# A change to a kernel

A Trainium2 kernel in raw Bass for eight cores. Each change is traced through the code before it is run; then its result is given, and at the end why.

## The inputs

From the reference program:

~~~python
D_MODEL = 1024
BATCH = 1
SEQ = 2048
DEPTH = 1
CHUNK = 64
Q_BLOCK = 128
CONV_WIDTH = 31
D_CONV = D_MODEL // 2
N_HEADS = 4
HEAD_DIM = 64
V_DIM = 2 * HEAD_DIM
D_ATTN = N_HEADS * V_DIM
D_QK = N_HEADS * 2 * HEAD_DIM
N_BRANCH = 2
EPS = 1e-6
IN_GROUPS = (2 * D_CONV, D_CONV, D_QK, D_QK, D_ATTN, D_ATTN, N_BRANCH * D_MODEL)
D_IN = 2 * D_CONV + D_CONV + 2 * D_QK + 2 * D_ATTN + N_BRANCH * D_MODEL
kernel_name = "hybrid_conformer_conv_diff_attn_gated_block"
_drawn_inputs = setup_inputs
def setup_inputs(seed: int = 0) -> dict:
    key = jax.random.key(seed)
    ks = jax.random.split(key, 17)
    n = jax.random.normal
    L = DEPTH
    return {
        "x": n(ks[0], (BATCH, SEQ, D_MODEL), jnp.float32),
        "w_in": n(ks[1], (L, D_MODEL, D_IN), jnp.float32) * D_MODEL ** -0.5,
        "conv_w": n(ks[2], (L, CONV_WIDTH, D_CONV), jnp.float32) * CONV_WIDTH ** -0.5,
        "conv_b": n(ks[3], (L, D_CONV), jnp.float32) * 0.01,
        "conv_ln_g": 1.0 + 0.05 * n(ks[4], (L, D_CONV), jnp.float32),
        "conv_ln_b": 0.01 * n(ks[5], (L, D_CONV), jnp.float32),
        "w_conv_proj": n(ks[6], (L, D_CONV, D_MODEL), jnp.float32) * D_CONV ** -0.5,
        "lambda_q1": 0.1 * n(ks[7], (L, HEAD_DIM), jnp.float32),
        "lambda_k1": 0.1 * n(ks[8], (L, HEAD_DIM), jnp.float32),
        "lambda_q2": 0.1 * n(ks[9], (L, HEAD_DIM), jnp.float32),
        "lambda_k2": 0.1 * n(ks[10], (L, HEAD_DIM), jnp.float32),
        "subln_g": 1.0 + 0.05 * n(ks[11], (L, V_DIM), jnp.float32),
        "w_attn_proj": n(ks[12], (L, D_ATTN, D_MODEL), jnp.float32) * D_ATTN ** -0.5,
        "w_out": n(ks[13], (L, D_MODEL, D_MODEL), jnp.float32) * D_MODEL ** -0.5,
        "norm_pre_g": 1.0 + 0.05 * n(ks[14], (L, D_MODEL), jnp.float32),
        "norm_post_g": 1.0 + 0.05 * n(ks[15], (L, D_MODEL), jnp.float32),
    }
def setup_inputs(seed=0):
    import zlib
    import numpy as np
    out = dict(_drawn_inputs(seed))
    spreads = {}
    factors = {'conv_b': 7.372,
     'conv_ln_b': 8.0,
     'lambda_k1': 21.696,
     'lambda_q2': 21.562,
     'lambda_k2': 40.224,
     'lambda_q1': 8.0}
    for name, (base, spread) in spreads.items():
        noise = np.random.default_rng([zlib.crc32(name.encode()), seed]).standard_normal(out[name].shape)
        drawn = base * np.exp(spread * noise) if base else spread * noise
        out[name] = __import__('jax').numpy.asarray(drawn.astype(out[name].dtype))
    for name, factor in factors.items():
        out[name] = (out[name] * factor).astype(out[name].dtype)
    return out
~~~

## The kernel

This version passes the check below. Parts that the changes do not touch are left out, as marked.

~~~python
import numpy as np
import concourse.bass as bass
from concourse import mybir
F32 = mybir.dt.float32
F32R = mybir.dt.float32r
ALU = mybir.AluOpType
ACT = mybir.ActivationFunctionType
CORES = 8
P = 128
SEQ = 2048
D_MODEL = 1024
D_CONV = 512
N_HEADS = 4
HEAD_DIM = 64
MAPS = 2
CHUNK = 64
TAPS = 31
PAD = TAPS - 1
# ... lines 19 to 21 left out
BANK = 512
BANKS = 8
KD = D_MODEL // P
CT = D_CONV // P
TILES = SEQ // P
OWN = 2
SEG = P + PAD
OWN_T = OWN * SEG
HALO_TILES = -(-OWN_T // P)
HALO_ROWS = -(-OWN_T // HALO_TILES)
STEPS = OWN * N_HEADS
Q_SCALE = HEAD_DIM ** -0.5
A_IN, B_IN, KEY, VALUE, Z_CONV, QUERY, Z_ATTN, GATE0, GATE1, GATE2, GATE3, CONV_OUT = range(12)
GROUPS = 12
CHUNKS = 4
CHUNK_COLS = 1024
LATE_CHUNKS = 4 + KD
GROUP_COLUMN = {A_IN: 0, B_IN: 512, Z_CONV: 1024, QUERY: 1536, KEY: 2048, VALUE: 2560, Z_ATTN: 3072,
                GATE0: 3584, GATE1: 4096, GATE2: 4608, GATE3: 5120}
# ... lines 41 to 46 stand in the diff
def step_tile(s):
    return STEP_ORDER[s][0]
def step_head(s):
    return STEP_ORDER[s][1]
def last_step(tile):
    return max(s for s in range(STEPS) if step_tile(s) == tile)
def key_blocks(s):
    return (step_tile(s) + 1) * SEQ // OWN // BANK
PAIR = 2
def pieces(s):
    return [(b, m) for b in range(key_blocks(s) // PAIR) for m in range(MAPS)]
FRONT = {2: 2, 3: 2, 4: 2, 5: 1, 6: 2, 7: 2}
TURNED = 2
COPIES_BETWEEN = (4, 5)
SEAM = TILES - 2
def map_parts(s):
    return sum(key_blocks(before) // PAIR for before in range(s + 1))
def scores_of(s):
    return [("s", s, *piece) for piece in pieces(s)] if s < STEPS else []
FIRST = [(("a", 0), 0), (("a", 1), 1), (("a", 2), 2), (("a", 3), 3), (("ssq",), 7), (("b", 0), 4), (("b", 1), 5),
         (("rstd",), 7), (("b", 2), 6), (("b", 3), 7)]
def middle_jobs():
    def tokens(t):
        return [("k", t), ("v", t), ("k_t", t)]
    def own(kind):
        return [(kind, i) for i in range(OWN)]
    jobs = [("zc", c) for c in range(CT)] + tokens(0) + own("q")
    jobs += tokens(1) + own("za") + own("g0")
    jobs += tokens(2) + own("g1") + own("g2")
    jobs += tokens(3) + own("g3")
    jobs += tokens(4) + tokens(5) + own("conv_t")
    jobs += tokens(6) + own("conv_back")
# ... lines 79 to 132 left out
class Memory:
    def __init__(self, nc):
        self.nc = nc
        self.base = (nc.sbuf_base + 63) // 64 * 64
    def at(self, name, offset, shape, dtype=F32):
        return self.nc.alloc_sbuf_tensor_at(name, shape, dtype, offset=self.base + offset)
KB = 1024
def build(nc, dram):
    from contextlib import ExitStack
    with ExitStack() as ctx:
        program(nc, ctx, dram)
def program(nc, ctx, dram):
    mem = Memory(nc)
    place = [0]
    def fixed(name, shape, dtype=F32):
        size = int(np.prod(shape[1:])) * 4
        tensor = mem.at(name, place[0], shape, dtype)
        place[0] += (size + 31) // 32 * 32
        return tensor
# ... lines 152 to 163 stand in the diff
    ln_rstd = fixed("ln_rstd", [P, OWN])
    halo_mean = fixed("halo_mean", [P, HALO_TILES])
    halo_rstd = fixed("halo_rstd", [P, HALO_TILES])
    own_mean = fixed("own_mean", [P, OWN])
    own_rstd = fixed("own_rstd", [P, OWN])
    ssq = fixed("ssq", [P, TILES])
    mean_sq = fixed("mean_sq", [P, TILES])
    rstd = fixed("rstd", [P, TILES])
    value_scale = fixed("value_scale", [P, TILES])
    minus_half = fixed("minus_half", [P, 4])
    lam = fixed("lam", [P, 10])
    row_max = fixed("row_max", [P, 2, 2, MAPS])
    neg_max = fixed("neg_max", [P, 2, MAPS])
    row_sum = fixed("row_sum", [P, STEPS, MAPS])
    coef = fixed("coef", [P, STEPS, 2])
    o_ssq = fixed("o_ssq", [P, STEPS])
    o_eps = fixed("o_eps", [P, STEPS])
    o_var = fixed("o_var", [P, STEPS])
    o_rstd = fixed("o_rstd", [P, STEPS])
# ... lines 183 to 192 left out
    own_hi = fixed("own_hi", [P, KD, OWN_T], F32R)
    own_lo = fixed("own_lo", [P, KD, OWN_T], F32R)
# ... lines 195 to 202 left out
    q_twice = mem.at("q_twice", ro + 18 * KB, [P, 2, MAPS, 2, HEAD_DIM])
# ... lines 204 to 208 left out
    assert mem.base + r0 + 64 * KB <= nc.sbuf_usable_end, (mem.base + r0 + 64 * KB, nc.sbuf_usable_end)
    keys = mem.at("keys", r1, [P, N_HEADS, MAPS, SEQ], F32R)
    values_at = r1 + 64 * KB
    values = mem.at("values", values_at, [P, TILES, D_CONV])
    kv_hi = [mem.at(f"kv_hi{n}", r0 + 32 * KB * n, [P, KD, BANK], F32R) for n in range(2)]
    kv_lo = [mem.at(f"kv_lo{n}", r0 + 32 * KB * n + 16 * KB, [P, KD, BANK], F32R) for n in range(2)]
    kv_raw = [mem.at(f"kv_raw{n}", r0 + 32 * KB * n + 16 * KB, [P, KD, BANK]) for n in range(2)]
    strip = [r1 + 8 * KB * n for n in range(2 * N_HEADS)]
    ring_at = [(strip[2 * u] + 4 * KB, strip[2 * u + 1] + 4 * KB) for u in range(4)] + [(extra_at, extra_at + 4 * KB)]
    w_hi = [mem.at(f"w_hi{u}", at[0], [P, CHUNK_COLS], F32R) for u, at in enumerate(ring_at)]
    w_lo = [mem.at(f"w_lo{u}", at[1], [P, CHUNK_COLS], F32R) for u, at in enumerate(ring_at)]
    w_raw = [mem.at(f"w_raw{u}", at[1], [P, CHUNK_COLS]) for u, at in enumerate(ring_at)]
    b_hi = [mem.at(f"b_hi{u}", strip[2 * u], [P, CHUNK_COLS], F32R) for u in range(CHUNKS)]
    b_lo = [mem.at(f"b_lo{u}", strip[2 * u + 1], [P, CHUNK_COLS], F32R) for u in range(CHUNKS)]
    b_raw = [mem.at(f"b_raw{u}", strip[2 * u + 1], [P, CHUNK_COLS]) for u in range(CHUNKS)]
    x_hi = [mem.at(f"x_hi{u}", rx + 8 * KB * u, [P, KD, P], F32R) for u in range(2)]
    x_lo = [mem.at(f"x_lo{u}", rx + 8 * KB * u + 4 * KB, [P, KD, P], F32R) for u in range(2)]
    x_raw = [mem.at(f"x_raw{u}", rx + 8 * KB * u + 4 * KB, [P, KD, P]) for u in range(2)]
# ... lines 227 to 234 stand in the diff
    gate_out_at = values_at + 12 * KB
    gate_piece = mem.at("gate_piece", gate_out_at, [P, OWN, BANK])
    place[0] = values_at + 16 * KB
    conv_in = fixed("conv_in", [P, CT, OWN_T])
    ln_rows = mem.at("ln_rows", values_at + 16 * KB, [P, OWN, D_CONV])
    conv_out_at = place[0]
    conv_out = fixed("conv_out", [P, CT, OWN * P])
    conv_lo = mem.at("conv_lo", conv_out_at, [P, CT, OWN * P], F32R)
    z_conv_at = place[0]
    z_conv = fixed("z_conv", [P, CT, OWN * P])
    conv_hi = mem.at("conv_hi", z_conv_at, [P, CT, OWN * P], F32R)
    rstd_cols = fixed("rstd_cols", [P, OWN_T])
    summed = fixed("summed", [P, HALO_TILES * HALO_ROWS])
    assert place[0] <= r0
    late_raw_at = [extra_at, extra_at + 4 * KB, rx + 8 * KB, rx + 12 * KB]
    late_raw = [mem.at(f"late_raw{u}", at, [P, CHUNK_COLS]) for u, at in enumerate(late_raw_at)]
    scores = mem.at("scores", r0, [P, 2, MAPS, SEQ])
    probs, probs_t = [], []
# ... lines 253 to 258 left out
    late_hi = [mem.at(f"late_hi{n}", at, [P, 2, D_MODEL], F32R) for n, at in enumerate(late_at)]
    late_lo = [mem.at(f"late_lo{n}", at + 8 * KB, [P, 2, D_MODEL], F32R) for n, at in enumerate(late_at)]
    attn_hi = mem.at("attn_hi", rx, [P, OWN, CT, P], F32R)
    attn_lo = mem.at("attn_lo", rx + 4 * KB, [P, OWN, CT, P], F32R)
    mixed_at = [q_parts_at, values_at + 24 * KB]
    mixed = [mem.at(f"mixed{i}", at, [P, D_MODEL]) for i, at in enumerate(mixed_at)]
    gate_back = mem.at("gate_back", distance_at, [P, OWN, D_MODEL])
    conv_back = mem.at("conv_back", r0 + 32 * KB, [P, OWN, D_MODEL])
    x_own = mem.at("x_own", values_at, [P, OWN, D_MODEL])
    post_g = mem.at("post_g", q_raw_at, [P, D_MODEL])
    mixed_parts_at = [r0 + 48 * KB, values_at + 8 * KB]
    mixed_hi = [mem.at(f"mixed_hi{i}", at, [P, KD, P], F32R) for i, at in enumerate(mixed_parts_at)]
    mixed_lo = [mem.at(f"mixed_lo{i}", at + 4 * KB, [P, KD, P], F32R) for i, at in enumerate(mixed_parts_at)]
    gained = mem.at("gained", values_at + 16 * KB, [P, OWN, D_MODEL])
    squares = mem.at("squares", late_raw_at[2], [P, OWN, 2, BANK])
    banks = ctx.enter_context(nc.psum_tensor("banks", [P, BANKS, BANK], F32))
    def sem(name):
        return ctx.enter_context(nc.semaphore(name))
    filled = [sem(f"filled{b}") for b in range(BANKS)]
# ... lines 278 to 284 stand in the diff
    w_loaded = [sem(f"w_loaded{u}") for u in range(RING)]
    w_hi_ready, w_lo_ready, w_used = sem("w_hi_ready"), sem("w_lo_ready"), sem("w_used")
    b_loaded = [sem(f"b_loaded{j}") for j in range(CHUNKS)]
    b_hi_ready, b_lo_ready = sem("b_hi_ready"), sem("b_lo_ready")
    kv_loaded = [[sem(f"kv_loaded{n}{j}") for j in range(CHUNKS)] for n in range(2)]
    kv_hi_ready = [sem(f"kv_hi_ready{n}") for n in range(2)]
    kv_lo_ready = [sem(f"kv_lo_ready{n}") for n in range(2)]
    rows_loaded = [sem("rows_loaded_early"), sem("rows_loaded_late0"), sem("rows_loaded_late1")]
    own_mean_ready, own_rstd_ready, diag_ready = sem("own_mean_ready"), sem("own_rstd_ready"), sem("diag_ready")
    ssq_ready, mean_sq_ready = sem("ssq_ready"), sem("mean_sq_ready")
    rstd_ready, value_scale_ready = sem("rstd_ready"), sem("value_scale_ready")
    b_sigmoid, conv_in_ready, conv_step, z_silu = sem("b_sigmoid"), sem("conv_in_ready"), sem("conv_step"), sem("z_silu")
    ln_step, ln_var_ready, ln_rstd_ready = sem("ln_step"), sem("ln_var_ready"), sem("ln_rstd_ready")
    conv_act, conv_hi_ready, conv_lo_ready = sem("conv_act"), sem("conv_hi_ready"), sem("conv_lo_ready")
    sub_gain_set, attn_gate_set = sem("sub_gain_set"), sem("attn_gate_set")
    gate_spilled = [sem(f"gate_spilled{n}") for n in range(4)]
    gate_c_loaded, conv_spilled = sem("gate_c_loaded"), sem("conv_spilled")
    lam_step, lam_exp = sem("lam_step"), sem("lam_exp")
    x_loaded = [sem("x_loaded0"), sem("x_loaded1")]
# ... lines 304 to 327 left out
        engine.wait_ge(drained[b], count)
    def drains(job):
        return drained[PLACE[job][0]]
    def wait_late_split(engine, chunk):
        mine = late_by_vector(chunk)
        engine.wait_ge(late_lo_vector if mine else late_lo_pool,
                       len([c for c in range(chunk + 1) if late_by_vector(c) == mine]))
    def wait_used(engine, n):
        group, j = STREAM[n // CHUNKS], n % CHUNKS
        if j == CHUNKS - 1:
            wait_filled(engine, LAST_JOB[group])
        else:
            engine.wait_ge(w_used, (CHUNKS - 1) * (n // CHUNKS) + j + 1)
    def own_cols(i):
        return slice(i * SEG + PAD, (i + 1) * SEG)
    def rows_slot(t):
        return 0 if t < EARLY_ROWS else 1 + (t - EARLY_ROWS) % 2
    def rows_tile(t):
        return rows_early if t < EARLY_ROWS else rows_late[(t - EARLY_ROWS) % 2]
# ... lines 347 to 362 stand in the diff
                if n >= RING:
                    wait_used(sp, n - RING)
                sp.dma_start(w_raw[n % RING][:, :], dram["w_early"][CHUNKS * group + j, :, :])\
                    .then_inc(w_loaded[n % RING], 16)
        def load_b(j):
            sp.dma_start(b_raw[j][:, :], dram["w_early"][CHUNKS * B_IN + j, :, :]).then_inc(b_loaded[j], 16)
        def load_kv(n, j):
            sp.dma_start(kv_raw[n][:, 2 * j:2 * j + 2, :].rearrange("p k c -> p (k c)"),
                         dram["w_early"][CHUNKS * (KEY, VALUE)[n] + j, :, :]).then_inc(kv_loaded[n][j], 16)
        def load_x(t):
            if t == 1:
                wait_filled(sp, ("rstd",))
                sp.wait_ge(lam_step, 2)
            elif t >= 2:
                wait_filled(sp, ("v", t - 2))
            sp.dma_start(x_raw[t % 2][:, :, :].rearrange("p k c -> p (k c)"), dram["x_cols"][t, :, :])\
                .then_inc(x_loaded[t % 2], 16)
        def load_rows(t):
            if t == 0:
                sp.wait_ge(summed_step, 2 * CHUNKS - 1)
                sp.wait_ge(own_lo_ready, KD)
            elif t < EARLY_ROWS:
                sp.wait_ge(ssq_ready, t)
            elif t < EARLY_ROWS + 2:
                wait_filled(sp, ("g3", OWN - 1))
            else:
                sp.wait_ge(ssq_ready, t - 1)
            sp.dma_start(rows_tile(t)[:, :], dram["x_rows"][t, :, :]).then_inc(rows_loaded[rows_slot(t)], 16)
        def spill_gates(n):
# ... lines 392 to 404 stand in the diff
            load_kv(0, j)
        load_rows(0)
        for j in range(CHUNKS):
            load_kv(1, j)
        load_x(1)
        load_rows(1)
        load_stream(QUERY)
        load_x(2)
        load_rows(2)
        load_stream(Z_ATTN)
        load_stream(GATE0, (0,))
        load_x(3)
        load_rows(3)
        load_stream(GATE0, (1, 2, 3))
        load_stream(GATE1)
        spill_gates(0)
        load_stream(GATE2, (0,))
        load_x(4)
        load_rows(4)
# ... lines 424 to 434 left out
        for n in range(2):
            sp.wait_ge(gate_spilled[n], 16)
            sp.dma_start(gate_c[:, :, n * BANK:(n + 1) * BANK], dram["gate_spill"][n]).then_inc(gate_c_loaded, 16)
        for t in range(6, TILES):
# ... lines 439 to 441 left out
            if t == 10:
# ... lines 443 to 445 left out
                sp.dma_start(dram["conv_spill"], gate_c[:, :, :]).then_inc(conv_spilled, 16)
        def load_late(n):
# ... lines 448 to 453 left out
            sp.dma_start(late_raw[n % LATE_SLOTS][:, :], dram["w_late"][n, :, :])\
# ... lines 455 to 458 left out
        sp.dma_start(post_g[:, :], dram["norm_post"].to_broadcast((P, D_MODEL))).then_inc(post_g_loaded, 16)
        for job in scores_of(STEPS - 1):
            wait_drained(sp, job)
        for n in range(2):
            sp.wait_ge(gate_spilled[2 + n], 16)
            sp.dma_start(gate_back[:, :, n * BANK:(n + 1) * BANK], dram["gate_spill"][2 + n])\
# ... lines 465 to 467 left out
        sp.dma_start(conv_back[:, :, :], dram["conv_spill"]).then_inc(conv_back_loaded, 16)
# ... lines 469 to 473 left out
        sp.dma_start(x_own[:, :, :], dram["own_rows"].rearrange("i p d -> p i d")).then_inc(x_own_loaded, 16)
        for i in range(OWN):
            for half in range(2):
                sp.wait_ge(y_ready, 2 * i + half + 1)
                cols = slice(half * BANK, (half + 1) * BANK)
                sp.dma_start(dram["y"][i, :, cols], gained[:, i, cols]).then_inc(y_stored, 16)
        sp.wait_ge(y_stored, 16 * OWN * 2)
    @block.scalar
    def _(act):
        def split_own(k):
            act.wait_ge(first_own_loaded if k == 0 else own_loaded[k // 2], 16)
            nc.scalar.activation(own_hi[:, k, :], own_raw[:, k, :], ACT.Copy, scale=norm_g[:, k:k + 1])\
                .then_inc(own_hi_ready, 1)
        def square_own(j):
            if j >= 2:
                act.wait_ge(summed_step, 2 * (j - 2) + 1)
            nc.scalar.activation(squared[j % 2][:, :, :], own_raw[:, 2 * j:2 * j + 2, :], ACT.Square)\
                .then_inc(squared_ready, 1)
        def split_first(k):
            part = slice(k * BANK, (k + 1) * BANK)
            act.wait_ge((first_w_loaded, w_loaded[0])[k], 16)
            nc.scalar.copy(w_hi[0][:, part], w_raw[0][:, part]).then_inc((first_w_hi, w_hi_ready)[k], 1)
# ... lines 496 to 500 left out
        def split_b(j):
            act.wait_ge(b_loaded[j], 16)
            nc.scalar.copy(b_hi[j][:, :], b_raw[j][:, :]).then_inc(b_hi_ready, 1)
        def split_kv(n, j):
            act.wait_ge(kv_loaded[n][j], 16)
            for k in (2 * j, 2 * j + 1):
                nc.scalar.activation(kv_hi[n][:, k, :], kv_raw[n][:, k, :], ACT.Copy, scale=norm_g[:, k:k + 1])\
                    .then_inc(kv_hi_ready[n], 1)
        def split_x(t):
            act.wait_ge(x_loaded[t % 2], 16 * (t // 2 + 1))
            nc.scalar.copy(x_hi[t % 2][:, :, :], x_raw[t % 2][:, :, :]).then_inc(x_hi_ready, 1)
        def measure(t):
            turn = t + 1 if t < EARLY_ROWS else (t - EARLY_ROWS) // 2 + 1
            act.wait_ge(rows_loaded[rows_slot(t)], 16 * turn)
            nc.scalar.activation(rows_tile(t)[:, :], rows_tile(t)[:, :], ACT.Square, accum_out=ssq[:, t:t + 1])\
                .then_inc(ssq_ready, 1)
        def project_out(job, i, out, func):
            wait_filled(act, job)
            nc.scalar.activation(out, bank(job), func, scale=own_rstd[:, i:i + 1]).then_inc(drains(job), 1)
        def gates_out(n):
            if n >= 1:
                act.wait_ge(gate_spilled[n - 1], 16)
            for i in range(OWN):
                project_out((f"g{n}", i), i, gate_piece[:, i, :], ACT.Sigmoid)
        def sigmoid_b(c):
# ... lines 526 to 532 stand in the diff
                for c in range(CT):
                    done = nc.scalar.activation(conv_out[:, c, i * P:(i + 1) * P], bank(job)[:, c * P:(c + 1) * P],
                                                ACT.Silu, bias=ln_bias[:, c:c + 1], scale=ln_gain[:, c:c + 1])
                done.then_inc(drains(job), 1)
        def scale_keys(t):
            wait_filled(act, ("k", t))
            act.wait_ge(rstd_ready, t + 1)
            if t >= 2:
                wait_filled(act, ("k_t", t - 2))
            nc.scalar.activation(k_rows[:, t % 2, :], bank(("k", t)), ACT.Copy,
                                 scale=rstd[:, t:t + 1]).then_inc(drains(("k", t)), 1)
        def split_keys(t):
            wait_filled(act, ("k_t", t))
            turned = bank(("k_t", t)).rearrange("p (h c) -> p h c", h=N_HEADS)
# ... lines 547 to 561 stand in the diff
        square_own(0)
        for j in range(1, CHUNKS):
            split_own(2 * j)
            split_own(2 * j + 1)
            split_w(A_IN, (j,))
            square_own(j)
        for j in range(CHUNKS):
            split_b(j)
        act.wait_ge(lam_step, 2)
        for j in range(2):
            nc.scalar.activation(lam[:, 2 + j:3 + j], lam[:, j:j + 1], ACT.Exp).then_inc(lam_exp, 1)
        split_w(Z_CONV, (0, 1))
        wait_filled(act, ("rstd",))
        nc.scalar.copy(rstd_cols[:, :], bank(("rstd",))[:, 0:OWN_T]).then_inc(drains(("rstd",)), 1)
        split_w(Z_CONV, (2, 3))
        split_x(0)
        split_kv(0, 0)
        split_kv(0, 1)
        split_kv(0, 2)
# ... lines 581 to 590 left out
        for c in range(CT):
# ... lines 592 to 727 left out
        for n in LATE_IN_STEP[STEPS + 1]:
            split_late(n)
        split_mixed(0)
        for n in LATE_IN_STEP[STEPS + 2]:
            split_late(n)
        measure_out(STEPS - 1)
        split_attention(1)
        square_rows(0, 0)
        split_mixed(1)
        square_rows(0, 1)
        for half in range(2):
            square_rows(1, half)
    @block.gpsimd
    def _(pool):
        nc.gpsimd.memset(ones[:, :], 1.0).then_inc(const_set, 1)
        nc.gpsimd.memset(summed[:, OWN_T:], 0.0).then_inc(const_set, 1)
        nc.gpsimd.memset(minus_half[:, :], -0.5)
        nc.gpsimd.memset(ident[:, :], 0.0).then_inc(const_set, 1)
# ... lines 746 to 752 stand in the diff
        nc.gpsimd.tensor_tensor(halo_rstd[0:HALO_ROWS, :], halo_mean[0:HALO_ROWS, :],
                                minus_half[0:HALO_ROWS, 0:HALO_TILES], ALU.pow).then_inc(own_rstd_ready, 1)
        pool.wait_ge(const_set, 4)
        pool.wait_ge(own_rstd_ready, 1)
        for j in range(HALO_TILES):
            nc.gpsimd.tensor_scalar(diag[0:HALO_ROWS, j, :], ident[0:HALO_ROWS, 0:HALO_ROWS],
                                    halo_rstd[0:HALO_ROWS, j:j + 1], 1.0, ALU.mult, ALU.mult).then_inc(diag_ready, 1)
        nc.gpsimd.tensor_tensor(own_rstd[:, :], own_mean[:, :], minus_half[:, 0:OWN], ALU.pow)\
            .then_inc(own_rstd_ready, 1)
        def make_rstd(t):
            pool.wait_ge(ssq_ready, t + 1)
            nc.gpsimd.tensor_scalar(mean_sq[:, t:t + 1], ssq[:, t:t + 1], 1.0 / D_MODEL, EPS, ALU.mult, ALU.add)\
                .then_inc(mean_sq_ready, 1)
            pool.wait_ge(mean_sq_ready, t + 1)
            nc.gpsimd.tensor_tensor(rstd[:, t:t + 1], mean_sq[:, t:t + 1], minus_half[:, 0:1], ALU.pow)\
                .then_inc(rstd_ready, 1)
            if t == 0:
                pool.wait_ge(lam_step, 9)
# ... lines 771 to 783 left out
        nc.gpsimd.tensor_tensor(rows, rows, sub_gain[:, :].unsqueeze(1).broadcast_to([P, OWN * N_HEADS, P]),
# ... lines 785 to 809 left out
        def double_query(s):
# ... lines 811 to 815 left out
            for m in range(MAPS):
                done = nc.gpsimd.tensor_scalar(q_twice[:, s % 2, m, :, :],
                                               rows[:, m, :].unsqueeze(1).broadcast_to([P, 2, HEAD_DIM]),
# ... lines 819 to 841 left out
    def _(dve):
# ... lines 843 to 849 left out
        def split_own(k):
            dve.wait_ge(own_hi_ready, k + 1)
            nc.vector.scalar_tensor_tensor(out=own_lo[:, k, :], in0=own_raw[:, k, :], scalar=norm_g[:, k:k + 1],
                                           in1=own_hi[:, k, :].bitcast(F32), op0=ALU.mult, op1=ALU.subtract)\
                .then_inc(own_lo_ready, 1)
        def add_squares(j):
            dve.wait_ge(squared_ready, j + 1)
            pair = squared[j % 2]
            if j == 0:
                nc.vector.tensor_tensor(summed[:, 0:OWN_T], pair[:, 0, :], pair[:, 1, :], ALU.add).then_inc(summed_step, 1)
# ... lines 860 to 862 left out
            nc.vector.tensor_tensor(summed[:, 0:OWN_T], summed[:, 0:OWN_T], pair[:, 0, :], ALU.add)\
                .then_inc(summed_step, 1)
        def split_b(j):
            dve.wait_ge(b_hi_ready, j + 1)
            subtract_high(b_lo[j][:, :], b_raw[j][:, :], b_hi[j][:, :], b_lo_ready)
        def split_kv(n, j):
            for k in (2 * j, 2 * j + 1):
                dve.wait_ge(kv_hi_ready[n], k + 1)
                nc.vector.scalar_tensor_tensor(out=kv_lo[n][:, k, :], in0=kv_raw[n][:, k, :], scalar=norm_g[:, k:k + 1],
# ... lines 872 to 876 left out
        def drain_a(c):
            wait_filled(dve, ("a", c))
            nc.vector.tensor_tensor(conv_in[:, c, :], bank(("a", c))[:, 0:OWN_T], rstd_cols[:, :], ALU.mult)\
                .then_inc(drains(("a", c)), 1)
        def drain_b(c):
# ... lines 882 to 884 left out
            nc.vector.tensor_tensor(b_rows[:, c % 2, :], bank(("b", c))[:, 0:OWN_T], rstd_cols[:, :], ALU.mult)\
# ... lines 886 to 898 left out
        def conv_taps(first, end):
            for tap in range(first, end):
                for c in range(CT):
                    src = conv_in[:, c, :].rearrange("p (i n) -> p i n", i=OWN)[:, :, tap:tap + P]
                    dst = conv_out[:, c, :].rearrange("p (i n) -> p i n", i=OWN)
                    if tap == 0:
                        dve.wait_ge(conv_in_ready, c + 1)
                        nc.vector.tensor_scalar(dst, src, taps[:, c, 0:1], conv_bias[:, c:c + 1], ALU.mult, ALU.add)\
                            .then_inc(conv_step, 1)
                        continue
                    dve.wait_ge(conv_step, CT * (tap - 1) + c + 1)
                    nc.vector.scalar_tensor_tensor(out=dst, in0=src, scalar=taps[:, c, tap:tap + 1], in1=dst,
# ... lines 911 to 934 left out
        def gate_conv(i, half):
            job = ("yc", i, half)
            cols = slice(half * BANK, (half + 1) * BANK)
# ... lines 938 to 941 left out
        def split_keys(t):
# ... lines 943 to 945 left out
            for m in range(MAPS):
                high = slice(m * HEAD_DIM, (m + 1) * HEAD_DIM)
                low = slice((1 - m) * HEAD_DIM, (2 - m) * HEAD_DIM)
# ... lines 949 to 981 left out
        def subtract_maps(s):
# ... lines 983 to 985 left out
            for b in range(key_blocks(s) // PAIR):
                part = slice(b * PAIR * BANK, (b + 1) * PAIR * BANK)
                nc.vector.scalar_tensor_tensor(out=probs[s][:, part], in0=scores[:, s % 2, 1, part],
                                               scalar=coef[:, s, 1:2], in1=scores[:, s % 2, 0, part],
                                               op0=ALU.mult, op1=ALU.add).then_inc(probs_ready, 1)
        def gate_out(s):
            job = ("pv", s)
            i, cols = step_tile(s), slice(step_head(s) * P, (step_head(s) + 1) * P)
# ... lines 994 to 1009 left out
        def mix(i, half):
            job = ("ya", i, half)
            cols = slice(half * BANK, (half + 1) * BANK)
# ... lines 1013 to 1018 left out
        def apply_gain(i, half):
            job = ("out", i, half)
            cols = slice(half * BANK, (half + 1) * BANK)
# ... lines 1022 to 1024 left out
        def finish_rows(i):
# ... lines 1026 to 1034 left out
            for half in range(2):
                cols = slice(half * BANK, (half + 1) * BANK)
# ... lines 1037 to 1040 left out
        def set_distance(b):
            part = distance[:, b * BANK:(b + 1) * BANK]
# ... lines 1043 to 1046 left out
                dve.wait_ge(masks_step, done)
            nc.vector.tensor_scalar(masks[:, :], part, position[:, 1:2], MASKED, ALU.is_ge, ALU.mult)\
                .then_inc(masks_step, 1)
            dve.wait_ge(masks_step, done + 1)
            nc.vector.tensor_scalar(part, part, position[:, 0:1], None, ALU.subtract).then_inc(masks_step, 1)
            dve.wait_ge(masks_step, done + 2)
            nc.vector.scalar_tensor_tensor(out=part, in0=part, scalar=-1.0, in1=part, op0=ALU.mult, op1=ALU.min)\
                .then_inc(masks_step, 1)
            dve.wait_ge(masks_step, done + 3)
            nc.vector.tensor_tensor(part, part, masks[:, :], ALU.add).then_inc(masks_step, 1)
        def split_mixed(i):
            for g in range(2):
                dve.wait_ge(mixed_hi_ready, 2 * i + g + 1)
                part = slice(4 * g, 4 * (g + 1))
                subtract_high(mixed_lo[i][:, part, :].rearrange("p k c -> p (k c)"), bank(("m_t", i, g)),
                              mixed_hi[i][:, part, :].rearrange("p k c -> p (k c)"), drains(("m_t", i, g)))
        for j in range(CHUNKS):
            split_own(2 * j)
# ... lines 1065 to 1077 stand in the diff
                                ALU.mult, ALU.add).then_inc(own_mean_ready, 1)
        done = nc.vector.tensor_scalar(own_mean[:, :], sums[:, HALO_TILES:HALO_TILES + OWN], 1.0 / D_MODEL, EPS,
                                       ALU.mult, ALU.add)
        done.then_inc(own_mean_ready, 1)
        dve.wait_ge(own_mean_ready, 2)
        nc.vector.engine_nop().then_inc(drains(("ssq",)), 1)
        dve.wait_ge(lam_exp, 2)
        nc.vector.tensor_tensor(lam[:, 4:5], lam[:, 3:4], lam[:, 2:3], ALU.subtract).then_inc(lam_step, 1)
        dve.wait_ge(lam_step, 3)
        nc.vector.tensor_scalar(lam[:, 5:6], lam[:, 4:5], -LAMBDA_INIT, None, ALU.add).then_inc(lam_step, 1)
        dve.wait_ge(lam_step, 4)
        nc.vector.tensor_scalar(lam[:, 6:7], lam[:, 5:6], -1.0, 1.0, ALU.mult, ALU.max).then_inc(lam_step, 1)
        dve.wait_ge(lam_step, 5)
        nc.vector.tensor_tensor(lam[:, 7:8], lam[:, 6:7], lam[:, 5:6], ALU.max).then_inc(lam_step, 1)
        dve.wait_ge(lam_step, 6)
        nc.vector.reciprocal(lam[:, 8:9], lam[:, 7:8]).then_inc(lam_step, 1)
        dve.wait_ge(lam_step, 7)
        nc.vector.tensor_scalar(lam[:, 9:10], lam[:, 8:9], lam[:, 8:9], EPS, ALU.mult, ALU.mult).then_inc(lam_step, 1)
        dve.wait_ge(lam_step, 8)
# ... lines 1097 to 1099 left out
        for c in range(CT):
# ... lines 1101 to 1119 left out
        for c in range(CT):
            drain_z(c)
        neg_lambda = lam[:, 5:6]
        conv_taps(0, 2)
# ... lines 1124 to 1128 left out
        conv_taps(2, 6)
        split_x(2)
        conv_taps(6, 9)
        split_w(Z_ATTN, (0, 1))
        conv_taps(9, 10)
        split_w(Z_ATTN, (2, 3))
        conv_taps(10, 12)
        split_w(GATE0, (0,))
        conv_taps(12, 13)
# ... lines 1138 to 1142 left out
        conv_taps(13, 15)
        split_w(GATE0, (3,))
        split_w(GATE1, (0,))
        conv_taps(15, 17)
        split_w(GATE1, (1,))
        conv_taps(17, 18)
        split_w(GATE1, (2, 3))
        conv_taps(18, 20)
        split_w(GATE2, (0,))
        conv_taps(20, 21)
# ... lines 1153 to 1156 left out
        conv_taps(21, 22)
        split_w(GATE2, (2,))
        conv_taps(22, 24)
        split_w(GATE2, (3,))
        split_w(GATE3, (0,))
        conv_taps(24, 26)
        split_w(GATE3, (1,))
        split_w(GATE3, (2, 3))
        conv_taps(26, 28)
# ... lines 1166 to 1170 left out
        conv_taps(28, 31)
# ... lines 1172 to 1260 left out
    def _(pe):
# ... lines 1262 to 1272 left out
        def three(out, high, low, w_high, w_low, first, last):
            for part, (a, w) in enumerate(((high, w_high), (low, w_high), (high, w_low))):
                done = nc.tensor.matmul(out, a, w, start=first and part == 0, stop=last and part == 2)
# ... lines 1276 to 1278 left out
        def channels(slot, k, c):
            cols = slice((k % 2) * BANK + c * P, (k % 2) * BANK + (c + 1) * P)
            return w_hi[slot][:, cols], w_lo[slot][:, cols]
        outs = [claim(("a", c))[:, 0:OWN_T] for c in range(CT)]
        for j in range(CHUNKS):
            pair = (2 * j, 2 * j + 1)
            for part in range(3):
                for k in pair:
                    if part == 0:
# ... lines 1288 to 1292 left out
                    elif part == 1:
# ... lines 1294 to 1296 left out
                    for c in range(CT):
                        wh, wl = channels(stream_at(A_IN, j) % RING, k, c)
                        last = k == KD - 1 and part == 2
                        done = nc.tensor.matmul(outs[c], wl if part == 2 else wh,
                                                own_lo[:, k, :] if part == 1 else own_hi[:, k, :],
                                                start=k == 0 and part == 0, stop=last)
# ... lines 1303 to 1306 left out
        def sum_squares():
# ... lines 1308 to 1313 left out
            for i in range(OWN):
                done = nc.tensor.matmul(out[:, HALO_TILES + i:HALO_TILES + i + 1], summed[:, own_cols(i)], ones[:, 0:1],
# ... lines 1316 to 1324 left out
        for c in range(CT):
            out = claim(("b", c))
            for k in range(KD):
                pe.wait_ge(b_lo_ready, k // 2 + 1)
                cols = slice((k % 2) * BANK + c * P, (k % 2) * BANK + (c + 1) * P)
                done = three(out[:, 0:OWN_T], b_hi[k // 2][:, cols], b_lo[k // 2][:, cols],
                             own_hi[:, k, :], own_lo[:, k, :], k == 0, k == KD - 1)
# ... lines 1332 to 1339 left out
        def token_rows(kind, t):
# ... lines 1341 to 1343 left out
            for k in range(KD):
                pe.wait_ge(kv_lo_ready[n], k + 1)
                done = three(out, x_hi[t % 2][:, k, :], x_lo[t % 2][:, k, :], kv_hi[n][:, k, :], kv_lo[n][:, k, :],
                             k == 0, k == KD - 1)
# ... lines 1348 to 1356 left out
        def own_channels(kind, group):
            outs = [claim((kind, c)) for c in range(CT)]
            for j in range(CHUNKS):
                wait_w(group, j)
                for c in range(CT):
                    for k in (2 * j, 2 * j + 1):
                        own = [part[:, k, :].rearrange("p (i n) -> p i n", i=OWN)[:, :, PAD:SEG]
                               for part in (own_hi, own_lo)]
                        done = three(outs[c][:, 0:OWN * P].rearrange("p (i n) -> p i n", i=OWN),
                                     *channels(stream_at(group, j) % RING, k, c), *own, k == 0, k == KD - 1)
# ... lines 1367 to 1370 left out
        def own_rows(kind, group):
            outs = [claim((kind, i)) for i in range(OWN)]
            for j in range(CHUNKS):
                wait_w(group, j)
                slot = stream_at(group, j) % RING
                for i in range(OWN):
                    for k in (2 * j, 2 * j + 1):
                        cols = slice((k % 2) * BANK, (k % 2 + 1) * BANK)
                        done = three(outs[i], own_hi[:, k, own_cols(i)], own_lo[:, k, own_cols(i)],
                                     w_hi[slot][:, cols], w_lo[slot][:, cols], k == 0, k == KD - 1)
# ... lines 1381 to 1384 left out
        def conv_out_rows():
            pe.wait_ge(conv_lo_ready, 1)
            for i in range(OWN):
                for half in range(2):
                    out = claim(("yc", i, half))
                    for c in range(CT):
                        wait_w(CONV_OUT, c)
                        slot = stream_at(CONV_OUT, c) % RING
                        cols = slice(half * BANK, (half + 1) * BANK)
                        own = slice(i * P, (i + 1) * P)
                        done = three(out, conv_hi[:, c, own], conv_lo[:, c, own], w_hi[slot][:, cols],
                                     w_lo[slot][:, cols], c == 0, c == CT - 1)
# ... lines 1397 to 1410 left out
        pe.wait_ge(conv_step, TAPS * CT)
        for i in range(OWN):
            turn(("conv_t", i), [conv_out[:, c, i * P:(i + 1) * P] for c in range(CT)])
        tokens(6)
        for i in range(OWN):
            wait_drained(pe, ("conv_t", i))
            turn(("conv_back", i), [ln_rows[:, i, c * P:(c + 1) * P] for c in range(CT)])
# ... lines 1418 to 1424 left out
        def score(s, b, m):
# ... lines 1426 to 1430 left out
            for half in range(PAIR):
                block = PAIR * b + half
                for part in range(2):
                    done = nc.tensor.matmul(out[:, half * BANK:(half + 1) * BANK], q_parts[:, s % 2, m, part, :],
                                            keys[:, step_head(s), m, block * BANK:(block + 1) * BANK],
                                            start=part == 0, stop=part == 1)
# ... lines 1437 to 1458 left out
        def late(n, half):
            cols = slice(half * BANK, (half + 1) * BANK)
# ... lines 1461 to 1473 left out
        def project_mixed(i, half, k_tiles):
            job = ("out", i, half)
            out = claim(job) if k_tiles[0] == 0 else bank(job)
            for k in k_tiles:
# ... lines 1478 to 1480 left out
                done = three(out, mixed_hi[i][:, k, :], mixed_lo[i][:, k, :], *late(CHUNKS + k, half),
                             k == 0, k == KD - 1)
            if k_tiles[-1] == KD - 1:
# ... lines 1484 to 1515 left out
        project_mixed(0, 0, range(KD))
# ... lines 1517 to 1520 left out
        project_mixed(0, 1, range(2, KD // 2))
        turn_mixed(1)
        project_mixed(0, 1, range(KD // 2, KD))
        for half in range(2):
            project_mixed(1, half, range(KD))
def kernel(x, w_in, conv_w, conv_b, conv_ln_g, conv_ln_b, w_conv_proj, lambda_q1, lambda_k1, lambda_q2,
           lambda_k2, subln_g, w_attn_proj, w_out, norm_pre_g, norm_post_g):
    import concourse.bacc as bacc
    from concourse.bass_utils import run_bass_kernel_spmd
    def columns(w):
        return np.ascontiguousarray(w[0].reshape(-1, P).T)
    def chunked(w):
        if w.shape[1] == BANK:
            w = w.reshape(CHUNKS, 2, P, BANK).transpose(0, 2, 1, 3)
        return w.reshape(-1, P, CHUNK_COLS)
    early = []
    for group in range(GROUPS):
        if group == CONV_OUT:
            early.append(chunked(w_conv_proj[0]))
        else:
            early.append(chunked(w_in[0][:, GROUP_COLUMN[group]:GROUP_COLUMN[group] + BANK]))
    rows = np.ascontiguousarray(x[0])
    shared = {
        "w_early": np.ascontiguousarray(np.concatenate(early)),
# ... lines 1545 to 1559 stand in the diff
        firsts = [P * (core + CORES * i) for i in range(OWN)]
# ... lines 1561 to 1571 stand in the diff
    dram["y"] = nc.dram_tensor("y", (OWN, P, D_MODEL), F32, kind="ExternalOutput").ap()
    dram["gate_spill"] = nc.dram_tensor("gate_spill", (4, P, OWN, BANK), F32, kind="Internal").ap()
    dram["conv_spill"] = nc.dram_tensor("conv_spill", (P, OWN, D_MODEL), F32, kind="Internal").ap()
    build(nc, dram)
    results = run_bass_kernel_spmd(nc, in_maps, core_ids=list(range(CORES))).results
    tiles = np.concatenate([np.stack([results[core]["y"][i] for core in range(CORES)]) for i in range(OWN)])
    return tiles.reshape(1, SEQ, D_MODEL)
~~~

## The check

Each version is built for the chip and then run in the instruction-level simulator with its race detector on. The run must end, and the outputs must be finite and agree with the reference within bounds. A version can fail by a data race, a semaphore race, a deadlock, NaN or inf, wrong values, a read of memory that it has not written, or a refusal by the build. The simulator fills memory that was never written with NaN and refuses most reads of bytes that still belong to an earlier tile.

## Change 1, to the kernel above

~~~diff
--- before.py
+++ after.py
@@ -41,6 +41,7 @@
 STREAM = (A_IN, Z_CONV, QUERY, Z_ATTN, GATE0, GATE1, GATE2, GATE3, CONV_OUT)
 RING = 5
 EARLY_ROWS = 5
+SMALL = CT * (TAPS + 3) + 2
 def slope(head):
     return 2.0 ** (-8.0 * (head + 1) / N_HEADS)
 STEP_ORDER = ((0, 0), (0, 1), (1, 0), (1, 1), (0, 2), (0, 3), (1, 2), (1, 3))
@@ -152,12 +153,10 @@
     ident = fixed("ident", [P, P])
     ones = fixed("ones", [P, P])
     sub_gain = fixed("sub_gain", [P, P])
-    taps = fixed("taps", [P, CT, TAPS])
-    norm_g = fixed("norm_g", [P, KD])
-    position = fixed("position", [P, 2])
-    conv_bias = fixed("conv_bias", [P, CT])
-    ln_gain = fixed("ln_gain", [P, CT])
-    ln_bias = fixed("ln_bias", [P, CT])
+    small = fixed("small", [P, SMALL])
+    taps = small[:, 0:CT * TAPS].rearrange("p (c t) -> p c t", c=CT)
+    conv_bias, ln_gain, ln_bias = (small[:, CT * (TAPS + n):CT * (TAPS + n + 1)] for n in range(3))
+    position = small[:, SMALL - 2:SMALL]
     ln_stats = fixed("ln_stats", [P, OWN, 6])
     ln_moments = fixed("ln_moments", [P, OWN, 2])
     ln_var = fixed("ln_var", [P, OWN])
@@ -227,8 +226,10 @@
     lam_in = mem.at("lam_in", rx + 8 * KB, [P, 4, HEAD_DIM])
     lam_prod = mem.at("lam_prod", rx + 9 * KB, [P, 2, HEAD_DIM])
     diag = mem.at("diag", rx + 10 * KB, [P, HALO_TILES, HALO_ROWS])
-    own_raw = mem.at("own_raw", values_at, [P, KD, OWN_T])
-    squared_at = values_at + KD * OWN_T * 4
+    own_all = mem.at("own_all", values_at, [P, KD * (OWN_T + 1)])
+    norm_g, own_first = own_all[:, 0:KD], own_all[:, 0:KD + OWN_T]
+    own_raw = own_all[:, KD:].rearrange("p (k n) -> p k n", k=KD)
+    squared_at = values_at + 4 * KD * (OWN_T + 1)
     squared = [mem.at(f"squared{u}", squared_at + 2 * OWN_T * 4 * u, [P, 2, OWN_T]) for u in range(2)]
     b_rows = mem.at("b_rows", values_at + 4 * KB, [P, 2, OWN_T])
     rows_early = mem.at("rows_early", values_at + 8 * KB, [P, D_MODEL])
@@ -278,7 +279,6 @@
     drained = [sem(f"drained{b}") for b in range(BANKS)]
     const_loaded, const_set, masks_step = sem("const_loaded"), sem("const_set"), sem("masks_step")
     own_loaded = [sem(f"own_loaded{j}") for j in range(CHUNKS)]
-    gain_loaded = sem("gain_loaded")
     own_hi_ready, own_lo_ready = sem("own_hi_ready"), sem("own_lo_ready")
     squared_ready, summed_step = sem("squared_ready"), sem("summed_step")
     first_own_loaded, first_w_loaded, first_w_hi = sem("first_own_loaded"), sem("first_w_loaded"), sem("first_w_hi")
@@ -347,16 +347,15 @@
     block = ctx.enter_context(nc.Block())
     @block.sync
     def _(sp):
-        def load_own(j):
-            part = slice(2 * j, 2 * j + 2)
-            sp.dma_start(own_raw[:, part, :], dram["own_cols"][:, part, :]).then_inc(own_loaded[j], 16)
         def load_first():
             for k in range(2):
                 part = slice(k * BANK, (k + 1) * BANK)
-                sp.dma_start(own_raw[:, k, :], dram["own_cols"][:, k, :])\
-                    .then_inc((first_own_loaded, own_loaded[0])[k], 16)
                 sp.dma_start(w_raw[0][:, part], dram["w_early"][CHUNKS * A_IN, :, part])\
                     .then_inc((first_w_loaded, w_loaded[0])[k], 16)
+        def load_constants():
+            sp.dma_start(lam_in[:, :, :], dram["lambdas"].to_broadcast((P, 4, HEAD_DIM))).then_inc(const_loaded, 16)
+            sp.dma_start(small[:, :], dram["small"]).then_inc(const_loaded, 16)
+            sp.dma_start(sub_gain[:, :], dram["sub_gain"].to_broadcast((P, P))).then_inc(const_loaded, 16)
         def load_stream(group, chunks=range(CHUNKS)):
             for j in chunks:
                 n = stream_at(group, j)
@@ -392,13 +391,12 @@
             for i in range(OWN):
                 wait_drained(sp, (f"g{n}", i))
             sp.dma_start(dram["gate_spill"][n], gate_piece[:, :, :]).then_inc(gate_spilled[n], 16)
-        sp.dma_start(norm_g[:, :], dram["norm_pre"]).then_inc(gain_loaded, 16)
         load_first()
         for j in range(1, CHUNKS):
-            load_own(j)
             load_stream(A_IN, (j,))
         for j in range(CHUNKS):
             load_b(j)
+        load_constants()
         load_stream(Z_CONV)
         load_x(0)
         for j in range(CHUNKS):
@@ -526,7 +524,7 @@
             wait_drained(act, ("b", c))
             nc.scalar.activation(b_rows[:, c % 2, :], b_rows[:, c % 2, :], ACT.Sigmoid).then_inc(b_sigmoid, 1)
         def conv_swish():
-            act.wait_ge(const_loaded, 16 * 7)
+            act.wait_ge(const_loaded, 16 * 3)
             for i in range(OWN):
                 job = ("conv_back", i)
                 wait_filled(act, job)
@@ -547,15 +545,13 @@
             for m in range(MAPS):
                 rows = slice(m * HEAD_DIM, (m + 1) * HEAD_DIM)
                 nc.scalar.copy(keys[rows, :, m, t * P:(t + 1) * P], turned[rows, :, :]).then_inc(k_hi_ready, 1)
-        for dst, src in ((lam_in[:, :, :], dram["lambdas"].to_broadcast((P, 4, HEAD_DIM))),
-                         (taps[:, :, :], dram["conv_taps"]),
-                         (conv_bias[:, :], dram["conv_bias"]), (ln_gain[:, :], dram["ln_gain"]),
-                         (ln_bias[:, :], dram["ln_bias"]), (position[:, :], dram["position"]),
-                         (sub_gain[:, :], dram["sub_gain"].to_broadcast((P, P)))):
-            act.dma_start(dst, src).then_inc(const_loaded, 16)
+        act.dma_start(own_first, dram["own_first"]).then_inc(first_own_loaded, 16)
+        act.dma_start(own_raw[:, 1, :], dram["own_cols"][:, 1, :]).then_inc(own_loaded[0], 16)
+        for j in range(1, CHUNKS):
+            part = slice(2 * j, 2 * j + 2)
+            act.dma_start(own_raw[:, part, :], dram["own_cols"][:, part, :]).then_inc(own_loaded[j], 16)
         act.wait_ge(const_set, 1)
         nc.scalar.activation(coef[:, 0, :], ones[:, 0:2], ACT.Copy)
-        act.wait_ge(gain_loaded, 16)
         for k in range(2):
             split_own(k)
             split_first(k)
@@ -746,7 +742,7 @@
         pool.wait_ge(const_set, 3)
         nc.gpsimd.affine_select(out=ident[:, :], in_=ident[:, :], compare_op=ALU.not_equal, fill=1.0,
                                 base=0, pattern=[[-1, P]], channel_multiplier=1).then_inc(const_set, 1)
-        pool.wait_ge(const_loaded, 16 * 7)
+        pool.wait_ge(const_loaded, 16 * 3)
         nc.gpsimd.tensor_scalar(sub_gain[:, :], sub_gain[:, :], 1.0 - LAMBDA_INIT, 1.0, ALU.mult, ALU.mult)\
             .then_inc(sub_gain_set, 1)
         pool.wait_ge(own_mean_ready, 2)
@@ -1065,13 +1061,13 @@
             split_own(2 * j + 1)
             split_w(A_IN, (j,))
             add_squares(j)
-        dve.wait_ge(const_loaded, 16 * 7)
+        for j in range(CHUNKS):
+            split_b(j)
+        dve.wait_ge(const_loaded, 16 * 3)
         for j in range(2):
             nc.vector.tensor_tensor_reduce(out=lam_prod[:, j, :], in0=lam_in[:, 2 * j, :], in1=lam_in[:, 2 * j + 1, :],
                                            scale=1.0, scalar=0.0, op0=ALU.mult, op1=ALU.add,
                                            accum_out=lam[:, j:j + 1]).then_inc(lam_step, 1)
-        for j in range(CHUNKS):
-            split_b(j)
         wait_filled(dve, ("ssq",))
         sums = bank(("ssq",))
         nc.vector.tensor_scalar(halo_mean[0:HALO_ROWS, :], sums[0:HALO_ROWS, 0:HALO_TILES], 1.0 / D_MODEL, EPS,
@@ -1545,15 +1541,11 @@
         "w_late": np.ascontiguousarray(np.concatenate([chunked(w_attn_proj[0]), chunked(w_out[0])])),
         "x_rows": rows.reshape(TILES, P, D_MODEL),
         "x_cols": np.ascontiguousarray(rows.reshape(TILES, P, KD, P).transpose(0, 3, 2, 1)).reshape(TILES, P, D_MODEL),
-        "norm_pre": columns(norm_pre_g),
         "norm_post": np.ascontiguousarray(norm_post_g),
-        "conv_taps": np.ascontiguousarray(conv_w[0].T.reshape(CT, P, TAPS).transpose(1, 0, 2)),
-        "conv_bias": columns(conv_b),
-        "ln_gain": columns(conv_ln_g),
-        "ln_bias": columns(conv_ln_b),
         "sub_gain": np.ascontiguousarray(subln_g),
         "lambdas": np.ascontiguousarray(np.stack([lambda_q1[0], lambda_k1[0], lambda_q2[0], lambda_k2[0]])[None]),
     }
+    taps = np.ascontiguousarray(conv_w[0].T.reshape(CT, P, TAPS).transpose(1, 0, 2)).reshape(P, CT * TAPS)
     padded = np.concatenate([np.zeros((PAD, D_MODEL), rows.dtype), rows])
     in_maps = []
     for core in range(CORES):
@@ -1561,11 +1553,15 @@
         own = np.concatenate([padded[first:first + SEG] for first in firsts])
         token = np.arange(P) + firsts[-1]
         chunk_end = (token // CHUNK + 1) * CHUNK
+        own_cols = np.ascontiguousarray(own.reshape(OWN_T, KD, P).transpose(2, 1, 0))
+        position = np.stack([token, chunk_end], axis=1).astype(np.float32)
         in_maps.append({
             **shared,
-            "own_cols": np.ascontiguousarray(own.reshape(OWN_T, KD, P).transpose(2, 1, 0)),
+            "own_cols": own_cols,
+            "own_first": np.ascontiguousarray(np.concatenate([columns(norm_pre_g), own_cols[:, 0, :]], axis=1)),
+            "small": np.ascontiguousarray(np.concatenate([taps, columns(conv_b), columns(conv_ln_g),
+                                                          columns(conv_ln_b), position], axis=1)),
             "own_rows": np.ascontiguousarray(np.stack([rows[first:first + P] for first in firsts])),
-            "position": np.ascontiguousarray(np.stack([token, chunk_end], axis=1).astype(np.float32)),
         })
     nc = bacc.Bacc("TRN2", target_bir_lowering=False, num_devices=CORES, dynamic_dma_scratch_size=2048)
     dram = {name: nc.dram_tensor(name, a.shape, F32, kind="ExternalInput").ap() for name, a in in_maps[0].items()}
~~~

### Trace

1. Hunks in diff order.
 - `SMALL = CT * (TAPS + 3) + 2` is added.
 - Five fixed tensors become one, `small`, with slices `taps`, `conv_bias`, `ln_gain`, `ln_bias` and `position`. `norm_g` leaves the fixed area.
 - `own_all` at `values_at` holds `norm_g` and `own_raw`. `squared_at` moves.
 - `gain_loaded` is removed.
 - SP loses `load_own` and the gain DMA and gains `load_constants` after the `load_b` calls.
 - ACT loses seven constant DMAs and issues five own-column DMAs. Its `gain_loaded` wait goes.
 - The `const_loaded` waits become 16*3 in `conv_swish`, Pool and DVE.
 - DVE runs `split_b` before the lambda products.
 - The host packs `own_first` and `small`.

2. Shapes. SMALL = 4*34+2 = 138. `taps` is columns 0:124. For n = 0, 1, 2 the slices are 124:128, 128:132 and 132:136, and `position` is 136:138. The host concatenates `taps` (124), `columns(conv_b)` (4), `columns(conv_ln_g)` (4), `columns(conv_ln_b)` (4) and `position` (2), in the same order. Within taps, host column c*31+t matches "p (c t) -> p c t". The old `conv_taps` array was [P, CT, TAPS] and is only reshaped. Token then chunk end also keeps its order. This closes.

3. OWN_T = 2*158 = 316. `own_all` has 8*317 = 2536 columns: 8 for the gain and 2528 for own_raw, and 2528 = 8*316. `own_first` is 0:324, and the host gives 8+316 = 324 columns. Column 8 is own_raw[:, 0, 0], which is where `own_cols[:, 0, :]` begins. The DMA of `own_cols[:, 1, :]` and the pairs 2:4, 4:6 and 6:8 cover k = 1..7 once each. `own_raw`, `taps` and the others are now access patterns rather than tensors. They are only sliced, as `turned[rows, :, :]` is on a rearranged pattern. A [P,1] fp32 slice is a legal pointer scalar, its start is a multiple of 4 bytes, and all operands start at partition 0.

4. Placement. `own_all` takes 10144 bytes. `squared[0]` is at 10144..12672 and `squared[1]` at 12672..15200, below `conv_in` at 16384. The new 32 bytes do not reach `conv_in` or `summed`. The fixed area shrinks: 512+32+32+3*32 = 672 bytes removed, 576 added.

5. Does anything overwrite `norm_g` (values_at + 0..32) while it is still needed? Its readers are `split_own` and `split_kv` on ACT and DVE, the last being n=1, k=7. Other tenants of the region include `b_rows` at +4 KB, `rows_early` at +8 KB, `gate_piece` at +12 KB and `conv_in` at +16 KB, none of which touches bytes 0..32. `values[:, 0, :]` covers 0..2048, and `x_own` comes far later. Tile 0 of values comes from the bank filled by job ("v", 0). The value drain itself is in left-out lines, but it can only use that finished bank. PE gives that job `pe.wait_ge(kv_lo_ready[n], k + 1)` for all eight k of n=1. Each kv_lo is a DVE instruction that reads `norm_g` itself after `dve.wait_ge(kv_hi_ready[n], k + 1)`, and each kv_hi is the ACT reader, with its increment attached to the instruction. So a finished ("v", 0) follows every printed read of the gain, and the chain closes through semaphores rather than queue order.

6. Who writes the gain before the first read? ACT's `split_own(0)` waits for `first_own_loaded` at 16, now met only by the `own_first` DMA, which carries both the gain and k=0. `split_own(1)` waits for `own_loaded[0]`, and the gain wait already stands earlier on ACT. DVE's `split_own(0)` waits for `own_hi_ready` 1, raised by an ACT instruction after that wait. Dropping `gain_loaded` leaves nothing uncovered in the printed code.

7. Counts on own loads. `first_own_loaded` gets one DMA. `own_loaded[0]` gets one (k=1), and `own_loaded[1..3]` one each. Each wait is for the full 16. The Trainium skill's DMA page says that only the full 16 means that all data landed and that in-flight DMAs sharing a semaphore can fill intermediate counts. Here nothing shares.

8. `const_loaded` is shared by three DMAs. Every printed wait is for 48, the total, so no partial count is consumed. All three DMAs are issued only in `load_constants`. No printed wait for 16*7 remains.

9. Is there a cycle from the later constants? SP issues `load_first`, A_IN chunks 1..3 (n = 1..3, below RING, no wait), four `load_b` without waits, and then the constants. The first SP wait is inside Z_CONV at n=5, after them. So 48 arrives without help from any engine. Pool's earlier wait on it therefore cannot close a loop.

10. The DVE reorder. DVE `split_b(j)` needs `b_hi_ready` j+1. ACT runs its four `split_b` before `act.wait_ge(lam_step, 2)`, so DVE gets all four, then waits for 48, then raises `lam_step` to 2 and releases ACT. Does ACT before `split_b` depend on lambda? `square_own(2)` waits for `summed_step` 1 and `square_own(3)` for 3, both from DVE's first loop. No cycle. DVE's `lam_exp` 2 comes after ACT passes `lam_step` 2, and no printed line in between waits for DVE's later work.

11. `lam_in` at rx+8 KB is written later than before. The later tenant x_hi[1] starts at the same address. `load_x(1)` waits for `lam_step` 2, which follows both DVE products, and ACT's `split_x(1)` follows that load. `lam_prod` at +9 KB and `diag` at +10 KB are disjoint from the 1 KB `lam_in`. Closed.

12. Do `taps`, `conv_bias` and `position` have a wait before use? DVE passes 48 before its drains and `conv_taps(0, 2)`. The placement of the `set_distance` calls is left out, but none is printed before that wait. ACT's `conv_swish` has its own wait before `ln_gain` and `ln_bias`. Pool waits before rewriting `sub_gain` in place. All of `small` arrives by one DMA and nobody printed writes it.

13. Does `rows_early` (8192..12288) still wait for its predecessors? It overlaps own_raw k=6 and 7 and `squared[0]`. `load_rows(0)` waits for `summed_step` 7 (every squared read, and through it ACT's square reads) and `own_lo_ready` 8 (every own_raw split). `b_rows` (4096..6624) is written by DVE after `rstd_cols`, itself behind the sum of squares, so after all own_raw reads. `gate_piece` at 12288 overlaps `squared` as before, long after `summed` was complete. The 32-byte shift adds no new pair of neighbours.

14. Dropping the SP own loads leaves `load_first` with only the two W halves, on `first_w_loaded` and `w_loaded[0]`, once each. The DMAs of `load_first` and those of ACT have disjoint destinations. ACT's top-level `part` does not leak, since `split_first` binds its own.

15. Weighing. The riskiest new access is the late read of `norm_g` in a region that becomes `values`. It is closed by `pe.wait_ge(kv_lo_ready[n], k + 1)` ahead of the completion of ("v", 0). The second risk, the reordered lambda and `split_b` work, closes in step 10. What remains is a use of the gain, or of an old count, in the left-out lines. The forecast is a pass.

Verdict before the run: it passes the check (chance of passing: 91 in 100).

### Result

The version passed the check. It also gave the right result on a Trainium2 chip.

## Why change 1 passed

A near version read memory that it had not written, or went out of bounds:

~~~text
RuntimeError: Attempt to read data for sbuf tensor own_raw_137 (id: 94) accessed memory that's potentially conflicting with
  - own_first_136 (line 139, 
~~~

From that version to this one:

~~~diff
--- before.py
+++ after.py
@@ -227,7 +227,7 @@
     lam_prod = mem.at("lam_prod", rx + 9 * KB, [P, 2, HEAD_DIM])
     diag = mem.at("diag", rx + 10 * KB, [P, HALO_TILES, HALO_ROWS])
-    norm_g = mem.at("norm_g", values_at, [P, KD])
-    own_first = mem.at("own_first", values_at, [P, KD + OWN_T])
-    own_raw = mem.at("own_raw", values_at + 4 * KD, [P, KD, OWN_T])
+    own_all = mem.at("own_all", values_at, [P, KD * (OWN_T + 1)])
+    norm_g, own_first = own_all[:, 0:KD], own_all[:, 0:KD + OWN_T]
+    own_raw = own_all[:, KD:].rearrange("p (k n) -> p k n", k=KD)
     squared_at = values_at + 4 * KD * (OWN_T + 1)
     squared = [mem.at(f"squared{u}", squared_at + 2 * OWN_T * 4 * u, [P, 2, OWN_T]) for u in range(2)]
@@ -546,5 +546,5 @@
                 rows = slice(m * HEAD_DIM, (m + 1) * HEAD_DIM)
                 nc.scalar.copy(keys[rows, :, m, t * P:(t + 1) * P], turned[rows, :, :]).then_inc(k_hi_ready, 1)
-        act.dma_start(own_first[:, :], dram["own_first"]).then_inc(first_own_loaded, 16)
+        act.dma_start(own_first, dram["own_first"]).then_inc(first_own_loaded, 16)
         act.dma_start(own_raw[:, 1, :], dram["own_cols"][:, 1, :]).then_inc(own_loaded[0], 16)
         for j in range(1, CHUNKS):
~~~

The easiest place to break was the merged first load. `act.dma_start(own_first, dram["own_first"])` writes the gain and k=0 together, while later instructions read them as `norm_g` and `own_raw`. The near version gave the same bytes three separate `mem.at` tensors. The message reports a read of `own_raw` conflicting with `own_first`. The rule comes from the message and the stated check: the simulator refuses most reads of bytes that belong to another tensor, even at the same address. The pair is likely the `own_first` DMA and the first read of `own_raw[:, 0, :]`, in ACT's `split_own(0)`; the cut message does not name the instruction.

Here `own_all = mem.at("own_all", values_at, [P, KD * (OWN_T + 1)])` is the only allocation, and the three names are slices or a rearranged view of it. The DMA fills columns 0:324. `norm_g` is 0:8 and `own_raw[:, 0, :]` is 8:324, so writer and reader share one tensor. Timing is kept by `act.wait_ge(first_own_loaded if k == 0 else own_loaded[k // 2], 16)`, and the later life of the gain by `pe.wait_ge(kv_lo_ready[n], k + 1)` before ("v", 0) can finish. The addresses are identical in both versions; the near version on a chip is not run.

The trace in hindsight. The forecast was right. Steps 3 and 6 decided the merged load: 324 columns, `own_raw` starting at column 8, and one full wait of 16 before the first read. Step 3 noted that the names had become access patterns, but no step asked whether writer and reader must share one tensor, which is what separates this version from the near one. Step 5 rested partly on the left-out value drain, and steps 12 and 15 left open the left-out `set_distance` calls and uses of the gain. The simulator pass shows no refusal or reported race there in that run; the chip run separately gave the right result.

To carry over. When one DMA is changed to fill bytes that are read under several names, check that all the names are views of one allocated tensor, and that the first reader waits for that DMA's full count.
